# A change to a kernel

A Trainium2 kernel in raw Bass. Each change is traced through the code before it is run; then its result is given, and at the end why.

## The inputs

From the reference program:

~~~python
D_MODEL = 1024
BATCH = 1
SEQ = 512
DEPTH = 2
MEM_LEN = 256
SB_HEADS = 8
SB_HEAD_DIM = 64
SB_WIDTH = SB_HEADS * SB_HEAD_DIM
SB_BLOCK = 128
GDN_HEADS = 4
GDN_HEAD_DIM = 128
GDN_WIDTH = GDN_HEADS * GDN_HEAD_DIM
GDN_CHUNK = 64
CONV_WIDTH = 4
MIX_WIDTH = SB_WIDTH + GDN_WIDTH
OFF_SB = 3 * SB_WIDTH
OFF_GQKV = OFF_SB + 3 * GDN_WIDTH
OFF_GZ = OFF_GQKV + GDN_WIDTH
OFF_GA = OFF_GZ + GDN_HEADS
N_IN = OFF_GA + GDN_HEADS
XATTN_HEADS = 4
XATTN_HEAD_DIM = D_MODEL // XATTN_HEADS
D_FF = 2816
RMS_EPS = 1e-6
L2_EPS = 1e-6
F32 = jnp.float32
HEAD_DIM = 64
D_MIX = D_MODEL
N_HEADS_FOX = D_MIX // (2 * HEAD_DIM)
N_HEADS_DIL = D_MIX // (2 * HEAD_DIM)
D_FOX = N_HEADS_FOX * HEAD_DIM
D_DIL = N_HEADS_DIL * HEAD_DIM
N_IN_2 = 4 * D_FOX + N_HEADS_FOX + 4 * D_DIL
PLE_DIM = 256
ROPE_THETA = 500000.0
ROPE_DIM = HEAD_DIM // 4
DILATED_PATTERNS = ((128, 1), (512, 4), (2048, 16))
BLOCK = 128
EPS = 1e-6
NEG = -1e30
FORGET_BIAS_INIT = 3.0
_drawn_inputs = setup_inputs
def setup_inputs(seed=0):
    out = dict(first_inputs(seed))
    for name, value in second_inputs(seed + 1).items():
        if name != "x":
            out[name + "_2"] = value
    return out
def setup_inputs(seed=0):
    import zlib
    import numpy as np
    out = dict(_drawn_inputs(seed))
    spreads = {}
    factors = {'ffn1_norm': 4.939,
     'sb_out_norm': 4.295,
     'gdn_out_norm': 6.884,
     'xattn_norm': 8.0,
     'mem_norm': 8.0,
     'ffn2_norm': 7.545,
     'final_norm': 3.119,
     'norm_g_2': 3.229,
     'b_f_2': 47.808,
     'qk_norm_g_2': 5.925,
     'ple_norm_g_2': 12.395}
    for name, (base, spread) in spreads.items():
        noise = np.random.default_rng([zlib.crc32(name.encode()), seed]).standard_normal(out[name].shape)
        drawn = base * np.exp(spread * noise) if base else spread * noise
        out[name] = jnp.asarray(drawn.astype(out[name].dtype))
    for name, factor in factors.items():
        out[name] = (out[name] * factor).astype(out[name].dtype)
    return out
~~~

## The kernel

This version passes the check below. Parts that the changes do not touch are left out, as marked.

~~~python
from contextlib import ExitStack, contextmanager
import numpy as np
import concourse.bass as bass
from concourse import mybir
F32 = mybir.dt.float32
F32R = mybir.dt.float32r
I32 = mybir.dt.int32
ALU = mybir.AluOpType
ACT = mybir.ActivationFunctionType
AX = mybir.AxisListType
P = 128
D = 1024
S = 512
M = 256
DEPTH = 2
KC = D // P
TB = S // P
F = 2816
FC = F // P
EPS = 1e-6
# ... lines 21 to 23 left out
SB_HEADS, SB_DIM = 8, 64
GD_HEADS, GD_DIM = 4, 128
XA_HEADS, XA_DIM = 4, 256
HEADS2, DIM2 = 8, 64
ROPE_DIM, ROPE_THETA = 16, 500000.0
# ... lines 29 to 40 left out
    at, off = {}, 0
    for name, n in parts:
        at[name] = (off, n)
# ... lines 44 to 57 left out
        at, n = CON[name]
        c[:, at:at + n] = a
    r = np.arange(P)
    row, col = r[:, None], r[None, :]
# ... lines 62 to 69 left out
        at = CON["levels"][0] + n * P
# ... lines 71 to 75 left out
    inv = np.float32(ROPE_THETA) ** (-np.arange(half, dtype=np.float32) / np.float32(half))
# ... lines 77 to 89 left out
        at = CON["dilated"][0] + (TB - 1 - n) * P
# ... lines 91 to 94 left out
    def __init__(self, eng, sem, base=0):
        self.eng, self.sem, self.base, self.n = eng, sem, base, 0
# ... lines 97 to 100 left out
class Kernel:
    def __init__(self, nc, ctx):
        self.nc, self.ctx, self.scratch = nc, ctx, 0
        self.last_semaphores = ExitStack()
        sb = self.sbuf
        self.h = sb("h", [P, KC, S])
        self.xh = sb("x_hi", [P, KC, S], F32R)
        self.xl = sb("x_lo", [P, KC, S], F32R)
        self.raw = sb("slab_raw", [P, 2, SLAB])
        self.wh = sb("slab_hi", [P, 2, SLAB], F32R)
        self.wl = sb("slab_lo", [P, 2, SLAB], F32R)
        self.par = sb("params", [P, max(N_PAR1, N_PAR2)])
        self.con = sb("constants", [P, N_CON])
        self.ones = sb("ones", [P, P])
        self.fin = sb("final_gain", [P, KC])
        self.sumsq = sb("sum_of_squares", [P, S])
        self.ps = ctx.enter_context(nc.psum_tensor("banks", [P, 8, S], F32))
        self.loaded = [ctx.enter_context(nc.semaphore(f"slab_loaded_{j}")) for j in range(2)]
    def sbuf(self, name, shape, dt=F32, ctx=None):
        if ctx is not None:
            self.scratch += 1
            name = f"{name}_{self.scratch}"
        return (ctx or self.ctx).enter_context(self.nc.sbuf_tensor(name, shape, dt))
    def c(self, name, lo=0, n=None):
        at, size = CON[name]
        return self.con[:, at + lo:at + lo + (size - lo if n is None else n)]
    @contextmanager
    def phase(self, *names):
        nc = self.nc
        with ExitStack() as stack:
            sems = [stack.enter_context(nc.semaphore(n)) for n in names]
            with nc.Block() as block:
                yield block, sems
            self.last_semaphores.close()
            self.last_semaphores = stack.pop_all()
        nums = sorted(s.num for s in sems)
        runs = [[nums[0], nums[0] + 1]]
        for n in nums[1:]:
            if n == runs[-1][1]:
                runs[-1][1] = n + 1
            else:
                runs.append([n, n + 1])
        for a, b in runs:
            nc.gpsimd.sem_clear(range(a, b))
# ... lines 145 to 147 left out
    def project(self, tag, place, runs, norm=None):
        nc = self.nc
        base_pair, at, widths = place
        ps, raw, wh, wl = self.ps, self.raw, self.wh, self.wl
# ... lines 152 to 264 left out
    def slab_products(self, r, j, base=0, some=None, wait_x=None):
        nc, ps = self.nc, self.ps
        slot, b, part = j % 2, j // r.group, j % r.group
        xh, xl, cols = r.moving
        def w(at, n=P):
# ... lines 270 to 303 left out
    def norm_in_place(self, tag, a, gain):
        nc, ps = self.nc, self.ps
        with ExitStack() as ctx:
            sq = self.sbuf("squares", [P, 2, S], ctx=ctx)
            rstd = self.sbuf("rstd", [P, S], ctx=ctx)
            with self.phase(*(f"{tag}_{n}" for n in ("sq_ready", "sums", "total", "rstd_ready",
                                                     "y_ready"))) as (block, sems):
                sq_ready, sums, total, rstd_ready, y_ready = sems
# ... lines 312 to 328 left out
                def _(dve):
# ... lines 330 to 334 left out
                    dve.wait_ge(rstd_ready, 2)
# ... lines 336 to 343 left out
class InputNorm:
    def __init__(self, gain, loads=(), scratch=None):
        self.gain, self.loads, self.scratch = gain, loads, scratch
# ... lines 347 to 353 left out
    def sync(self, sp):
        landed = self.sems[0]
        for to, of in self.loads:
            sp.dma_start(to, of).then_inc(landed, 16)
    def tensor(self, pe):
        total = self.sems[1]
        self.k.nc.tensor.matmul(self.k.ps[:, 7, :], self.k.ones[:], self.k.sumsq[:], start=True, stop=True)             .then_inc(total, 1)
    def wait_x(self, c):
        self.k.nc.tensor.wait_ge(self.sems[5], c + 1)
    def scalar(self, act):
# ... lines 364 to 370 stand in the diff
            act.wait_ge(xn_ready, c + 1)
            nc.scalar.activation(self.k.xh[:, c, :], self.xn[:, c % 2, :], ACT.Copy).then_inc(hi_ready, 1)
    def vector(self, dve):
        landed, total, rstd_ready, xn_ready, hi_ready, lo_done = self.sems
        k, nc = self.k, self.k.nc
        def low(c):
            dve.wait_ge(hi_ready, c + 1)
            nc.vector.tensor_tensor(k.xl[:, c, :], self.xn[:, c % 2, :], k.xh[:, c, :].bitcast(F32),
                                    ALU.subtract).then_inc(lo_done, 1)
        if self.loads:
            dve.wait_ge(landed, 16 * len(self.loads))
        dve.wait_ge(rstd_ready, 2)
        for c in range(KC):
            if c >= 2:
                dve.wait_ge(lo_done, c - 1)
            nc.vector.scalar_tensor_tensor(out=self.xn[:, c % 2, :], in0=k.h[:, c, :],
                                           scalar=self.gain[:, c:c + 1], in1=self.rstd,
                                           op0=ALU.mult, op1=ALU.mult).then_inc(xn_ready, 1)
# ... lines 389 to 391 left out
class MemoryNorm:
    READY = 30
    def __init__(self, k, memT, gain, ctx):
        self.k, self.memT, self.gain = k, memT, gain
        self.mem = k.sbuf("memory", [P, KC, M], ctx=ctx)
        self.hi = k.sbuf("memory_hi", [P, KC, M], F32R, ctx=ctx)
        self.lo = k.sbuf("memory_lo", [P, KC, M], F32R, ctx=ctx)
        self.squares = k.sbuf("memory_squares", [P, KC, M], ctx=ctx)
        self.rstd = k.sbuf("memory_rstd", [P, M], ctx=ctx)
    def sync(self, sp, steps):
        sp.dma_start(self.mem[:], self.memT.rearrange("(c p) s -> p c s", p=P)).then_inc(steps, 16)
    def scalar(self, act, steps, s):
        nc = self.k.nc
        if s == 0:
            act.wait_ge(steps, 16)
# ... lines 407 to 413 stand in the diff
            act.wait_ge(steps, 20 + KC)
            nc.scalar.activation(self.hi[:], self.mem[:], ACT.Copy).then_inc(steps, 1)
    def tensor(self, pe, steps, s):
        if s == 1:
            pe.wait_ge(steps, 17)
# ... lines 419 to 421 left out
            mm.then_inc(steps, 1)
    def vector(self, dve, steps, s):
        nc = self.k.nc
        if s == 1:
            dve.wait_ge(steps, 20)
            for c in range(KC):
                nc.vector.scalar_tensor_tensor(out=self.mem[:, c, :], in0=self.mem[:, c, :],
                                               scalar=self.gain[:, c:c + 1], in1=self.rstd[:],
                                               op0=ALU.mult, op1=ALU.mult).then_inc(steps, 1)
        elif s == 2:
            dve.wait_ge(steps, 21 + KC)
            nc.vector.tensor_tensor(self.lo[:], self.mem[:], self.hi[:].bitcast(F32), ALU.subtract)               .then_inc(steps, 1)
class Run:
    def __init__(self, slabs, width, moving, evac, group=1, natural=False, extra=None, before=None,
                 side=None):
        self.side = side
        self.slabs, self.width, self.moving, self.evac = slabs, width, moving, evac
        self.group, self.natural, self.extra, self.before = group, natural, extra, before
# ... lines 440 to 448 left out
class CopyOut(Evacuation):
    def __init__(self, dest, cols=S, scale=None):
        self.dest, self.cols, self.scale = dest, cols, scale
    def vector(self, k, dve, job, nth, b, bank_free, aux_ready, chain):
        to, of = self.dest[:, bass.ds(job * 2, 2), 0:self.cols], k.ps[:, 2 * b:2 * b + 2, 0:self.cols]
# ... lines 454 to 458 left out
class NaturalOut(Evacuation):
    def __init__(self, dest, blocks):
        self.dest, self.blocks = dest, blocks
    def vector(self, k, dve, job, nth, b, bank_free, aux_ready, chain):
        src = k.ps[:, 2 * b:2 * b + self.blocks // 2, :].rearrange("p a (t c) -> p (a t) c", c=2 * P)
        k.nc.vector.tensor_copy(self.dest[:, :, bass.ds(job * 2 * P, 2 * P)], src).then_inc(bank_free, 1)
class AddOut(Evacuation):
    def __init__(self, chunks, scale, squares=None):
        self.chunks, self.scale, self.sq = chunks, scale, squares
# ... lines 468 to 486 left out
class SwigluOut(Evacuation):
    def __init__(self, hh, hl, silu, hid):
        self.hh, self.hl, self.silu, self.hid = hh, hl, silu, hid
# ... lines 490 to 492 left out
    def vector(self, k, dve, job, nth, b, bank_free, aux_ready, chain):
# ... lines 494 to 499 left out
        src = self.hid[:, b:b + 1, :]
# ... lines 501 to 503 left out
class GateOut(AddOut):
    def __init__(self):
        super().__init__(1, 1.0)
    def allocate(self, k, ctx):
        super().allocate(k, ctx)
        self.gate = k.sbuf("sigmoid_gate", [P, 2, S], ctx=ctx)
# ... lines 510 to 516 left out
    def vector(self, k, dve, job, nth, b, bank_free, aux_ready, chain):
# ... lines 518 to 523 left out
        nc.vector.tensor_tensor(h, h, self.gated[:, b:b + 1, :], ALU.add).then_inc(k.gate_added, 1)
# ... lines 525 to 528 left out
def split_input(k, tag, src_dram, hi, lo, buf, chunks):
    nc = k.nc
    with k.phase(f"{tag}_landed", f"{tag}_hi_ready") as (block, (landed, hi_ready)):
# ... lines 532 to 536 left out
        def _(act):
            act.wait_ge(landed, 16)
            for c in range(chunks):
                nc.scalar.activation(hi[:, c, :], buf[:, c, :], ACT.Copy).then_inc(hi_ready, 1)
# ... lines 541 to 545 left out
def build(nc, xT, memT, slabs, par1, par2, fin, con, pT, pos, out):
    with ExitStack() as ctx:
# ... lines 548 to 558 left out
        with nc.Fori(0, DEPTH) as layer:
            first_layer(k, layer, places(STREAM1, layer * (SLABS1 // 2)), memT, par1)
            k.settle()
        k.norm_in_place("final_norm", k.h, k.fin)
# ... lines 563 to 573 stand in the diff
    nc = k.nc
    with ExitStack() as ctx:
        sq = k.sbuf("x_squares", [P, 2, S], ctx=ctx)
        with k.phase("start_x", "start_constants", "start_hi", "start_split", "start_sq", "start_sums") \
# ... lines 578 to 590 left out
            def _(act):
                for j in range(2):
                    act.wait_ge(k.loaded[j], 16)
                    nc.scalar.activation(k.wh[:, j, :], k.raw[:, j, :], ACT.Copy).then_inc(hi_ready, 1)
# ... lines 595 to 600 left out
            def _(dve):
                nc.vector.memset(k.ones[:], 1.0)
                nc.vector.memset(k.sumsq[:], 0.0).then_inc(sums, 1)
                for j in range(2):
                    dve.wait_ge(hi_ready, j + 1)
                    nc.vector.tensor_tensor(k.wl[:, j, :], k.raw[:, j, :], k.wh[:, j, :].bitcast(F32),
                                            ALU.subtract).then_inc(split, 1)
# ... lines 608 to 623 left out
    at, n = table[name]
    return k.par[:, at:at + n]
def token_products(k, tag, w, out):
    nc, ps = k.nc, k.ps
    turned = ps[:, 1, 0:TB * 8].rearrange("p (t n) -> p t n", n=8)
    with ExitStack() as ctx:
        hi, lo = (k.sbuf(f"{tag}_{n}", [P, KC, P], F32R, ctx=ctx) for n in ("w_hi", "w_lo"))
        rows = k.sbuf(f"{tag}_rows", [8, S], ctx=ctx)
        with k.phase(*(f"{tag}_{n}" for n in ("zero", "w_hi", "w_lo", "ready", "rows", "turned"))) \
                as (block, (zeroed, hi_ready, lo_ready, ready, rows_ready, turned_ready)):
            wide = w.rearrange("p (k n) -> p k n", n=8)
# ... lines 635 to 664 left out
def ffn(k, tag, at, gain, loads=()):
# ... lines 666 to 677 left out
Z_COLS = 1280
def stick_breaking(k, place, qk, v, x, raw, z):
    nc, ps = k.nc, k.ps
    heads = SB_HEADS
    base_pair, at, widths = place
# ... lines 683 to 710 left out
                    def scores(h):
                        half = slice(64 * (h % 2), 64 * (h % 2) + 64)
                        if h >= 1:
                            pe.wait_ge(weights_ready, h)
                        for b in range(TB):
                            n = S - b * P
                            mm = nc.tensor.matmul(sc[:, KEY_AT[b]:KEY_AT[b] + n],
                                                  qk[half, 4 + h // 2, b * P:(b + 1) * P],
                                                  qk[half, h // 2, b * P:S], start=b != 3, stop=False,
                                                  skip_group_check=True)
                        mm.then_inc(z_ready, 1)
# ... lines 722 to 849 left out
def scaled_by_norm(k, tag, chunks, ones, width, gains, at, gates=None):
    nc, ps, n = k.nc, k.ps, len(chunks)
# ... lines 852 to 880 left out
                def low(c):
                    dve.wait_ge(hi_ready, c + 1)
                    nc.vector.tensor_tensor(k.xl[:, at + c, :], y[:, c % 2, :],
                                            k.xh[:, at + c, :].bitcast(F32), ALU.subtract) \
                      .then_inc(lo_ready, 1)
# ... lines 886 to 899 left out
UNITS = TB * GD_HEADS
CHUNK_W = GD_HEADS * P
def gdn_unit_norm(k, raw):
    nc, ps = k.nc, k.ps
# ... lines 904 to 930 left out
    nc, ps = k.nc, k.ps
    beta, gc, kend, bg, egl = (cols[n] for n in ("beta", "gc", "kend", "bg", "egl"))
    H = GD_HEADS
# ... lines 934 to 946 left out
                nc.tensor.matmul(ps[:, 1, 0:UNITS], k.c("cumul", 0, P), g[:], start=True, stop=True) \
# ... lines 948 to 1009 left out
                    nc.vector.tensor_tensor(a, a, k.c("cumul", 0, P).unsqueeze(1).broadcast_to([P, H, P]),
                                            ALU.mult)
# ... lines 1012 to 1017 left out
    nc, ps = k.nc, k.ps
    H = GD_HEADS
# ... lines 1020 to 1029 left out
        kb_ready, turned, products, turned_used, products_used, chain_sem, dt_ready, d_ready = sems
# ... lines 1031 to 1038 left out
                    nc.tensor.transpose(bank(b)[:, h, :], at(4, c, h), k.c("ident"))
                for h in range(H):
                    mm = nc.tensor.transpose(bank(b + 1)[:, h, :], at(8, c, h), k.c("ident"))
# ... lines 1042 to 1056 left out
                    mm = nc.tensor.transpose(bank(c)[:, h, :], dt[:, c * H + h, :], k.c("ident"))
# ... lines 1058 to 1088 left out
    nc, ps = k.nc, k.ps
    H = GD_HEADS
# ... lines 1091 to 1095 left out
        bt_ready, m1_ready, m1_copied, p_ready, updated = sems
# ... lines 1097 to 1149 left out
    nc, ps = k.nc, k.ps
    H = GD_HEADS
# ... lines 1152 to 1176 left out
def gdn_scan(k, qkt, qdec, u_all, wt, kend_n, egl, out, z):
    nc, ps = k.nc, k.ps
    H = GD_HEADS
    with ExitStack() as ctx:
        state = k.sbuf("state", [P, H, P], ctx=ctx)
        vn = k.sbuf("v_new", [P, 2, H, P], ctx=ctx)
        with k.phase("sc_ws", "sc_vn", "sc_o", "sc_ds", "sc_state", "sc_chain", "sc_out") \
                as (block, sems):
            ws_ready, vn_ready, o_ready, ds_ready, state_ready, chain_sem, out_done = sems
# ... lines 1186 to 1212 left out
            def _(dve):
                chain = Chain(dve, chain_sem)
# ... lines 1215 to 1240 left out
def gated_delta_rule(k, raw, z, ab):
    def big(name, ctx):
        return k.sbuf(name, [P, UNITS, P], ctx=ctx)
# ... lines 1244 to 1246 left out
    with ExitStack() as outer:
        cols = {n: k.sbuf(f"gdn_{n}", [P, UNITS], ctx=outer) for n in ("beta", "gc", "kend", "bg", "egl")}
# ... lines 1249 to 1263 left out
def mixer(k, at):
    x = (k.xh, k.xl, S)
    with ExitStack() as ctx:
# ... lines 1267 to 1269 left out
        with ExitStack() as inner:
            qk = k.sbuf("sb_qk", [P, 8, S], ctx=inner)
            v = k.sbuf("sb_v", [P, TB, S], ctx=inner)
            k.project("mix_in", at("sb_qk"), [Run(4, SLAB, x, CopyOut(qk)),
                                              Run(2, SLAB, x, NaturalOut(v, TB), natural=True)],
                      norm=InputNorm(par(k, PAR1, "mix_norm")))
            token_products(k, "ab", par(k, PAR1, "w_ab"), ab)
# ... lines 1277 to 1287 stand in the diff
        return KEY_AT[b] if causal else b * S
    def first(b):
        return b if causal else 0
# ... lines 1291 to 1331 stand in the diff
                        for c in range(2):
                            for b in range(nb):
                                mm = nc.tensor.matmul(ps[:, 6 + c, :], value(h, c, b),
                                                      pt[:, place(b):place(b) + S],
                                                      start=b == 0, stop=b == nb - 1)
                    else:
# ... lines 1338 to 1340 left out
                        for b in range(nb):
                            mm = nc.tensor.matmul(ps[half, 6 + h // 2 % 2, b * P:S], value(h, 0, b),
                                                  pt[:, place(b):place(b) + S - b * P],
                                                  start=b == 0, stop=b == nb - 1, skip_group_check=True)
                    mm.then_inc(o_ready, 1)
                z(0)
                z(1)
# ... lines 1348 to 1354 stand in the diff
            @block.scalar
# ... lines 1356 to 1387 stand in the diff
            def _(dve):
# ... lines 1389 to 1429 stand in the diff
                        dve.wait_ge(lo_ready, c - 1)
                    bank = 6 + c % 2
                    if gate is not None:
                        nc.vector.tensor_tensor(y[:, c % 2, :], ps[:, bank, :], gate[:, c, :], ALU.mult) \
                          .then_inc(y_ready, 1)
                    else:
                        nc.vector.tensor_copy(y[:, c % 2, :], ps[:, bank, :]).then_inc(y_ready, 1)
                def low(c):
                    dve.wait_ge(hi_ready, c + 1)
                    nc.vector.tensor_tensor(k.xl[:, at + c, :], y[:, c % 2, :],
# ... lines 1440 to 1460 stand in the diff
                for c in last:
                    low(c)
def cross_attention(k, at, memT):
    x = (k.xh, k.xl, S)
    with ExitStack() as ctx:
# ... lines 1466 to 1477 left out
        def scores(out, h, tb):
            for c in range(2):
                mm = k.nc.tensor.matmul(out, q[:, 2 * h + c, tb * P:(tb + 1) * P], kt[:, 2 * h + c, :],
                                        start=c == 0, stop=c == 1)
            return mm
        def value(h, c, b):
            return v[:, b, (2 * h + c) * P:(2 * h + c + 1) * P]
        attend(k, "xa", XA_HEADS, 2, scores, value, M // P, causal=False)
    k.project("xa_out", at("xa_out"), [Run(4, SLAB, (k.xh, k.xl, S), AddOut(2, 1.0))])
def first_layer(k, layer, at, memT, par1):
    ffn(k, "ffn1", at, par(k, PAR1, "ffn1_norm"), loads=[(k.par[:, 0:N_PAR1], par1[layer])])
# ... lines 1489 to 1495 stand in the diff
    with ExitStack() as ctx:
        pi = k.sbuf("positions", [P, S], I32, ctx=ctx)
        ang = k.sbuf("angle", [P, S], ctx=ctx)
        turns = k.sbuf("turns", [P, S], ctx=ctx)
        with k.phase("rp_in", "rp_chain", "rp_angle", "rp_sin") as (block, (landed, chain_sem, angle, sines)):
            @block.sync
            def _(sp):
                sp.dma_start(pi[:], pos.broadcast_to([P, S])).then_inc(landed, 16)
                sp.wait_ge(landed, 16)
            @block.vector
            def _(dve):
                chain = Chain(dve, chain_sem)
                dve.wait_ge(landed, 16)
                chain(nc.vector.tensor_copy(ang[:], pi[:]))
                chain(nc.vector.tensor_scalar(ang[:], ang[:], k.c("inv_freq"), None, ALU.mult))
                chain(nc.vector.tensor_scalar(turns[:], ang[:], 1.0 / (2 * np.pi), None, ALU.mult))
                chain(nc.vector.tensor_scalar(turns[:], turns[:], MAGIC, None, ALU.add))
                chain(nc.vector.tensor_scalar(turns[:], turns[:], -MAGIC, None, ALU.add))
                for c in (C1, C2, C3):
                    chain(nc.vector.scalar_tensor_tensor(out=ang[:], in0=turns[:], scalar=-c, in1=ang[:],
# ... lines 1516 to 1521 stand in the diff
            @block.scalar
            def _(act):
                act.wait_ge(angle, 1)
                nc.scalar.activation(sin, ang[:], ACT.Sin).then_inc(sines, 1)
                nc.scalar.activation(cos, ang[:], ACT.Sin, scale=0.5).then_inc(sines, 1)
def qk_norm(k, tag, qk, gains, rope=None):
    nc, ps = k.nc, k.ps
    with ExitStack() as ctx:
        sq = k.sbuf("qk2_squares", [P, 8, S], ctx=ctx)
        with k.phase(*(f"{tag}_{n}" for n in ("sq", "sum", "log", "rstd", "y", "rot", "t", "c"))) \
                as (block, sems):
            sq_ready, sum_ready, log, rstd, y_ready, rot, t_ready, c_ready = sems
            @block.scalar
            def _(act):
# ... lines 1536 to 1542 left out
                for c in range(8):
                    act.wait_ge(log, c + 1)
                    nc.scalar.activation(sq[:, c, :], sq[:, c, :], ACT.Exp, scale=-0.5).then_inc(rstd, 1)
# ... lines 1546 to 1557 left out
            def _(dve):
                for c in range(8):
                    dve.wait_ge(rstd, c + 1)
# ... lines 1561 to 1563 left out
                if rope:
                    cos, sin = rope
                    for c in range(8):
                        dve.wait_ge(rot, c + 1)
                        nc.vector.tensor_tensor(sq[:, c, :], ps[:, c, :], sin, ALU.mult).then_inc(t_ready, 1)
                        nc.vector.tensor_tensor(qk[:, c, :], qk[:, c, :], cos, ALU.mult).then_inc(c_ready, 1)
                    for c in range(8):
# ... lines 1571 to 1633 stand in the diff
    gains = par(k, PAR2, "qk_g")
    with ExitStack() as ctx:
        dqk, fqk = (k.sbuf(n, [P, 8, S], ctx=ctx) for n in ("dil_qk", "fox_qk"))
# ... lines 1637 to 1643 stand in the diff
            norm=InputNorm(par(k, PAR2, "norm_g"), loads=[(k.par[:, 0:N_PAR2], par2[layer])]))
# ... lines 1645 to 1659 stand in the diff
        with ExitStack() as inner:
            buf = k.sbuf("embedding", [P, 2, S], ctx=inner)
            split_input(k, "ple", pT[layer].rearrange("(c p) s -> p c s", p=P), ph, pl, buf[:], 2)
        k.project("gate", at("gate"), [Run(KC, GSLAB, x, GateOut(), extra=(ph, pl))],
                  norm=InputNorm(par(k, PAR2, "ple_norm_g")))
# ... lines 1665 to 1668 left out
def ffn_slabs(w_in, w_out):
    gate, up = w_in[:, :F], w_in[:, F:]
# ... lines 1671 to 1675 left out
def lay_out(i):
# ... lines 1677 to 1681 left out
    par2 = np.zeros((DEPTH, P, N_PAR2), np.float32)
    def fill(to, table, name, a):
        at, n = table[name]
# ... lines 1685 to 1693 left out
        for name, src in (("ffn1_norm", "ffn1_norm"), ("mix_norm", "mix_norm"),
                          ("xattn_norm", "xattn_norm"), ("mem_norm", "mem_norm"),
                          ("ffn2_norm", "ffn2_norm"), ("sb_out_norm", "sb_out_norm"),
                          ("gdn_out_norm", "gdn_out_norm")):
# ... lines 1698 to 1702 left out
    fox = HEADS2 * DIM2
# ... lines 1704 to 1717 left out
    at = 0
# ... lines 1719 to 1737 left out
~~~

## The check

Each version is built for the chip and then run in the instruction-level simulator with its race detector on. The run must end, and the outputs must be finite and agree with the reference within bounds. A version can fail by a data race, a semaphore race, a deadlock, NaN or inf, wrong values, a read of memory that it has not written, or a refusal by the build. The simulator fills memory that was never written with NaN and refuses most reads of bytes that still belong to an earlier tile.

## Change 1, to the kernel above

~~~diff
--- before.py
+++ after.py
@@ -364,7 +364,8 @@
         landed, total, rstd_ready, xn_ready, hi_ready, lo_done = self.sems
         nc, rstd = self.k.nc, self.rstd
         act.wait_ge(total, 1)
-        nc.scalar.activation(rstd, self.k.ps[:, 7, :], ACT.Ln, scale=1.0 / D, bias=EPS)           .then_inc(rstd_ready, 1)
+        nc.scalar.activation(rstd, self.k.ps[:, 7, :], ACT.Ln, scale=1.0 / D, bias=EPS) \
+          .then_inc(rstd_ready, 1)
         act.wait_ge(rstd_ready, 1)
         nc.scalar.activation(rstd, rstd, ACT.Exp, scale=-0.5).then_inc(rstd_ready, 1)
         for c in range(KC):
@@ -407,7 +408,8 @@
             nc.scalar.activation(self.squares[:], self.mem[:], ACT.Square).then_inc(steps, 1)
         elif s == 1:
             act.wait_ge(steps, 18)
-            nc.scalar.activation(self.rstd[:], self.k.ps[:, 6, 0:M], ACT.Ln, scale=1.0 / D, bias=EPS)               .then_inc(steps, 1)
+            nc.scalar.activation(self.rstd[:], self.k.ps[:, 6, 0:M], ACT.Ln, scale=1.0 / D, bias=EPS) \
+              .then_inc(steps, 1)
             act.wait_ge(steps, 19)
             nc.scalar.activation(self.rstd[:], self.rstd[:], ACT.Exp, scale=-0.5).then_inc(steps, 1)
         elif s == 2:
@@ -563,11 +565,12 @@
         masks = CON["strict"][0]
         assert CON["levels"][0] == masks + P and CON["levels"][1] + P == 2 * S
         cos, sin = k.con[:, masks:masks + S], k.con[:, masks + S:masks + 2 * S]
-        rope_tables(k, pos, cos, sin)
+        tables = BiasTables(k, ctx)
+        rope_tables(k, pos, cos, sin, tables)
         k.settle()
         with nc.Fori(0, DEPTH) as layer:
             at = places(STREAM2, layer * (SLABS2 // 2) + DEPTH * SLABS1 // 2)
-            second_layer(k, layer, at, par2, pT, cos, sin)
+            second_layer(k, layer, at, par2, pT, cos, sin, tables)
             k.settle()
         finish(k, out)
 def start(k, xT, fin, con):
@@ -1277,11 +1280,11 @@
             stick_breaking(k, at("gdn"), qk, v, x, raw, z)
         gated_delta_rule(k, raw, z[:], ab)
     k.project("mix_out", at("mix_out"), [Run(4, SLAB, x, AddOut(2, 1.0))])
-def attend(k, tag, heads, kinds, scores, value, key_blocks, causal, gate=None, row_bias=None,
-           column_bias=None, mask=None, table=None, at=0):
+def attend(k, tag, heads, kinds, scores, value, key_blocks, causal, gate=None, bias=None, at=0):
     nc, ps = k.nc, k.ps
     units = heads * TB
     wide = kinds == 2
+    nb = TB if causal else key_blocks
     def blocks(tb):
         return tb + 1 if causal else key_blocks
     def place(b):
@@ -1291,41 +1294,53 @@
     cols = Z_COLS if causal else key_blocks * S
     turned = ps[:, 3:6, :].rearrange("p a s -> p (a s)")
     chunks = heads * 2 if wide else heads // 2
-    biased = row_bias is not None or table is not None
-    ops = 0 if not biased else (2 if mask is not None else 1)
+    B = 3
     with ExitStack() as ctx:
-        zs = k.sbuf("scores", [P, 2, S], ctx=ctx) if biased else None
-        prob = k.sbuf("weights", [P, 2, S], ctx=ctx)
+        prob = k.sbuf("weights", [P, B, S], ctx=ctx)
         pt = k.sbuf("weights_turned", [P, Z_COLS], ctx=ctx)
         y = k.sbuf("attended", [P, 2, S], ctx=ctx)
-        mx = k.sbuf("row_max", [P, 2], ctx=ctx)
-        nm = k.sbuf("minus_row_max", [P, 2], ctx=ctx)
-        sm = k.sbuf("row_sum", [P, 2], ctx=ctx)
-        ri = k.sbuf("row_scale", [P, 2], ctx=ctx)
-        names = ("z", "biased", "max", "neg", "exp", "inv", "p", "t", "pt", "o", "y", "hi", "lo", "gate")
+        mx, nm, sm, ri = (k.sbuf(n, [P, B], ctx=ctx) for n in ("row_max", "minus_row_max", "row_sum",
+                                                               "row_scale"))
+        names = ("z", "max", "neg", "exp", "inv", "p", "t", "pt_first", "pt_rest", "o", "y", "hi", "lo",
+                 "gate")
         with k.phase(*(f"{tag}_{n}" for n in names)) as (block, sems):
-            (z_ready, biased_s, max_ready, neg_ready, exp_done, inv_ready, p_ready, t_ready, pt_ready,
+            (z_ready, max_ready, neg_ready, exp_done, inv_ready, p_ready, t_ready, pt_first, pt_rest,
              o_ready, y_ready, hi_ready, lo_ready, gate_ready) = sems
+            def col(a, u):
+                return a[:, u % B:u % B + 1]
+            def due(u):
+                h = u // TB
+                if wide:
+                    return range(max(2 * h - 2, 0), 2 * h)
+                return range(h // 2 - 1, h // 2) if h >= 2 and h % 2 == 0 else ()
+            def due_low(u):
+                return due(u - TB) if u % TB == 0 and u >= TB else ()
             @block.tensor
             def _(pe):
                 def z(u):
                     h, tb = divmod(u, TB)
-                    if u >= 3:
-                        pe.wait_ge(exp_done, u - 2)
-                    scores(ps[:, u % 3, 0:blocks(tb) * P], h, tb).then_inc(z_ready, 1)
+                    if u >= B:
+                        pe.wait_ge(exp_done, u - B + 1)
+                    out = ps[:, u % 3, 0:blocks(tb) * P]
+                    mm = scores(out, h, tb)
+                    if bias is not None:
+                        mm = bias(out, h, tb)
+                    mm.then_inc(z_ready, 1)
                 def turn(u):
                     h, tb = divmod(u, TB)
                     pe.wait_ge(p_ready, u + 1)
                     if tb == 0 and h >= 1:
-                        pe.wait_ge(pt_ready, h)
+                        pe.wait_ge(pt_first, h)
+                    if tb == (1 if causal else 0) and h >= 1:
+                        pe.wait_ge(pt_rest, h)
                     for b in range(blocks(tb)):
                         to = place(b) + (tb - first(b)) * P
                         mm = nc.tensor.transpose(turned[:, to:to + P],
-                                                 prob[:, u % 2, b * P:(b + 1) * P], k.c("ident"))
+                                                 prob[:, u % B, b * P:(b + 1) * P], k.c("ident"))
                     mm.then_inc(t_ready, 1)
                 def out(h):
-                    pe.wait_ge(pt_ready, h + 1)
-                    nb = TB if causal else key_blocks
+                    pe.wait_ge(pt_first, h + 1)
+                    pe.wait_ge(pt_rest, h + 1)
                     if wide:
                         if h >= 1:
                             pe.wait_ge(y_ready, 2 * h)
@@ -1348,7 +1363,7 @@
                 for u in range(units):
                     if u + 2 < units:
                         z(u + 2)
-                    if u % TB == 0 and u > 0:
+                    if u % TB == 1 and u > TB:
                         out(u // TB - 1)
                     turn(u)
                 out(heads - 1)
@@ -1356,32 +1371,36 @@
             def _(act):
                 if gate is not None:
                     nc.scalar.activation(gate, gate, ACT.Silu).then_inc(gate_ready, 1)
+                def exp(u):
+                    n = blocks(u % TB) * P
+                    act.wait_ge(neg_ready, u + 1)
+                    if u >= B:
+                        act.wait_ge(t_ready, u - B + 1)
+                    nc.scalar.activation(prob[:, u % B, 0:n], ps[:, u % 3, 0:n], ACT.Exp, bias=col(nm, u),
+                                         accum_out=col(sm, u)).then_inc(exp_done, 1)
+                def scale(u):
+                    a = prob[:, u % B, 0:blocks(u % TB) * P]
+                    act.wait_ge(inv_ready, u + 1)
+                    nc.scalar.activation(a, a, ACT.Copy, scale=col(ri, u)).then_inc(p_ready, 1)
+                def copy_first(h):
+                    act.wait_ge(t_ready, (h + 1) * TB)
+                    if h >= 1:
+                        act.wait_ge(o_ready, h)
+                    nc.scalar.activation(pt[:, 0:S], turned[:, 0:S], ACT.Copy).then_inc(pt_first, 1)
                 def high(c):
                     act.wait_ge(y_ready, c + 1)
                     nc.scalar.activation(k.xh[:, at + c, :], y[:, c % 2, :], ACT.Copy).then_inc(hi_ready, 1)
+                exp(0)
                 for u in range(units):
-                    h, tb = divmod(u, TB)
-                    n = blocks(tb) * P
-                    src = zs[:, u % 2, 0:n] if biased else ps[:, u % 3, 0:n]
-                    act.wait_ge(neg_ready, u + 1)
-                    if u >= 2:
-                        act.wait_ge(t_ready, u - 1)
-                    nc.scalar.activation(prob[:, u % 2, 0:n], src, ACT.Exp, bias=nm[:, u % 2:u % 2 + 1],
-                                         accum_out=sm[:, u % 2:u % 2 + 1]).then_inc(exp_done, 1)
-                    if tb == 0 and h >= 1:
-                        act.wait_ge(t_ready, u)
-                        if h >= 2:
-                            act.wait_ge(o_ready, h - 1)
-                        nc.scalar.activation(pt[:, 0:cols], turned[:, 0:cols], ACT.Copy).then_inc(pt_ready, 1)
-                    if tb == 2:
-                        if wide and h >= 1:
-                            high(2 * h - 2)
-                            high(2 * h - 1)
-                        elif not wide and h >= 2 and h % 2 == 0:
-                            high(h // 2 - 1)
-                act.wait_ge(t_ready, units)
-                act.wait_ge(o_ready, heads - 1)
-                nc.scalar.activation(pt[:, 0:cols], turned[:, 0:cols], ACT.Copy).then_inc(pt_ready, 1)
+                    if u + 1 < units:
+                        exp(u + 1)
+                    scale(u)
+                    if u % TB == 0 and u >= TB:
+                        copy_first(u // TB - 1)
+                    if u % TB == 3:
+                        for c in due(u):
+                            high(c)
+                copy_first(heads - 1)
                 for c in range(chunks - (2 if wide else 1), chunks):
                     high(c)
             @block.vector
@@ -1389,41 +1408,24 @@
                 if gate is not None:
                     dve.wait_ge(gate_ready, 1)
                 def top(u):
-                    h, tb = divmod(u, TB)
-                    n = blocks(tb) * P
-                    src = ps[:, u % 3, 0:n]
                     dve.wait_ge(z_ready, u + 1)
-                    if biased:
-                        if u >= 2:
-                            dve.wait_ge(exp_done, u - 1)
-                        a = zs[:, u % 2, 0:n]
-                        if table is not None:
-                            nc.vector.tensor_tensor(a, src, table[:, S - n:S], ALU.add).then_inc(biased_s, 1)
-                        else:
-                            nc.vector.scalar_tensor_tensor(out=a, in0=src, scalar=row_bias(h, tb),
-                                                           in1=column_bias(h, n), op0=ALU.add,
-                                                           op1=ALU.add).then_inc(biased_s, 1)
-                        dve.wait_ge(biased_s, ops * u + 1)
-                        if mask is not None:
-                            d = zs[:, u % 2, n - P:n]
-                            nc.vector.tensor_tensor(d, d, mask, ALU.add).then_inc(biased_s, 1)
-                            dve.wait_ge(biased_s, ops * u + 2)
-                        src = a
-                    nc.vector.tensor_reduce(mx[:, u % 2:u % 2 + 1], src, AX.X, ALU.max).then_inc(max_ready, 1)
+                    nc.vector.tensor_reduce(col(mx, u), ps[:, u % 3, 0:blocks(u % TB) * P], AX.X, ALU.max) \
+                      .then_inc(max_ready, 1)
                     dve.wait_ge(max_ready, u + 1)
-                    if u >= 2:
-                        dve.wait_ge(exp_done, u - 1)
-                    nc.vector.tensor_scalar(nm[:, u % 2:u % 2 + 1], mx[:, u % 2:u % 2 + 1], -1.0, None,
-                                            ALU.mult).then_inc(neg_ready, 1)
-                def scale(u):
-                    n = blocks(u % TB) * P
+                    if u >= B:
+                        dve.wait_ge(exp_done, u - B + 1)
+                    nc.vector.tensor_scalar(col(nm, u), col(mx, u), -1.0, None, ALU.mult) \
+                      .then_inc(neg_ready, 1)
+                def invert(u):
                     dve.wait_ge(exp_done, u + 1)
-                    nc.vector.reciprocal(ri[:, u % 2:u % 2 + 1], sm[:, u % 2:u % 2 + 1]) \
-                      .then_inc(inv_ready, 1)
-                    dve.wait_ge(inv_ready, u + 1)
-                    a = prob[:, u % 2, 0:n]
-                    nc.vector.tensor_scalar(a, a, ri[:, u % 2:u % 2 + 1], None, ALU.mult) \
-                      .then_inc(p_ready, 1)
+                    if u >= B:
+                        dve.wait_ge(p_ready, u - B + 1)
+                    nc.vector.reciprocal(col(ri, u), col(sm, u)).then_inc(inv_ready, 1)
+                def copy_rest(h):
+                    dve.wait_ge(t_ready, (h + 1) * TB)
+                    if h >= 1:
+                        dve.wait_ge(o_ready, h)
+                    nc.vector.tensor_copy(pt[:, S:cols], turned[:, S:cols]).then_inc(pt_rest, 1)
                 def take(c):
                     dve.wait_ge(o_ready, c // 2 + 1 if wide else 2 * c + 2)
                     if c >= 2:
@@ -1440,21 +1442,21 @@
                                             k.xh[:, at + c, :].bitcast(F32), ALU.subtract) \
                       .then_inc(lo_ready, 1)
                 top(0)
+                top(1)
                 for u in range(units):
-                    h, tb = divmod(u, TB)
-                    if u + 1 < units:
-                        top(u + 1)
-                    scale(u)
-                    if tb == 1 and wide and h >= 1:
-                        take(2 * h - 2)
-                        take(2 * h - 1)
-                    if tb == 1 and not wide and h >= 2 and h % 2 == 0:
-                        take(h // 2 - 1)
-                    if tb == 3 and wide and h >= 1:
-                        low(2 * h - 2)
-                        low(2 * h - 1)
-                    if tb == 3 and not wide and h >= 2 and h % 2 == 0:
-                        low(h // 2 - 1)
+                    invert(u)
+                    if u + 2 < units:
+                        top(u + 2)
+                    if u % TB == 0 and u >= TB:
+                        copy_rest(u // TB - 1)
+                    for c in due_low(u):
+                        low(c)
+                    if u % TB == 2:
+                        for c in due(u):
+                            take(c)
+                copy_rest(heads - 1)
+                for c in due_low(units):
+                    low(c)
                 last = range(chunks - (2 if wide else 1), chunks)
                 for c in last:
                     take(c)
@@ -1489,7 +1491,7 @@
     mixer(k, at)
     cross_attention(k, at, memT)
     ffn(k, "ffn2", at, par(k, PAR1, "ffn2_norm"))
-def rope_tables(k, pos, cos, sin):
+def rope_tables(k, pos, cos, sin, tables):
     nc = k.nc
     MAGIC = 12582912.0
     C1, C2, C3 = 6.28125, 1.9350051879882812e-03, 3.0199e-07
@@ -1516,6 +1518,7 @@
                                                          op0=ALU.mult, op1=ALU.add))
                 chain(nc.vector.tensor_scalar(ang[:], ang[:], 3.14159, -3.14159, ALU.min, ALU.max))
                 nc.vector.tensor_scalar(ang[:], ang[:], 1.0, None, ALU.mult).then_inc(angle, 1)
+                tables.make(k, dve, chain)
                 dve.wait_ge(sines, 2)
                 chain(nc.vector.tensor_tensor(cos, cos, cos, ALU.mult))
                 nc.vector.tensor_scalar(cos, cos, -2.0, 1.0, ALU.mult, ALU.add)
@@ -1571,63 +1574,70 @@
                         dve.wait_ge(t_ready, c + 1)
                         dve.wait_ge(c_ready, c + 1)
                         nc.vector.tensor_tensor(qk[:, c, :], qk[:, c, :], sq[:, c, :], ALU.add)
-def forget_gates(k, f, crow, nrow):
+ROWS = 32 + HEADS2
+def forget_gates(k, f, key_sum, query_sum):
     nc, ps = k.nc, k.ps
     H = HEADS2
     with ExitStack() as ctx:
-        y = k.sbuf("forget_y", [P, TB, H], ctx=ctx)
+        y = k.sbuf("forget_y", [P, TB, ROWS], ctx=ctx)
         e = k.sbuf("forget_e", [P, TB, H], ctx=ctx)
-        with k.phase("fg_dve", "fg_act", "fg_soft", "fg_cols", "fg_cols_out", "fg_rows", "fg_out") \
-                as (block, sems):
-            dve_done, act_done, soft_ready, cols_ready, cols_out, rows_ready, rows_out = sems
+        high = k.sbuf("forget_high", [ROWS, S], F32R, ctx=ctx)
+        with k.phase("fg_dve", "fg_act", "fg_soft", "fg_rows") as (block, sems):
+            dve_done, act_done, soft_ready, rows_ready = sems
             @block.vector
             def _(dve):
                 chain = Chain(dve, dve_done)
                 bias = par(k, PAR2, "b_f").unsqueeze(1).broadcast_to([P, TB, H])
-                chain(nc.vector.tensor_tensor(y[:], f[:], bias, ALU.add))
-                chain(nc.vector.tensor_scalar(y[:], y[:], -1.0, None, ALU.mult))
-                chain(nc.vector.tensor_scalar(e[:], y[:], 40.0, None, ALU.min))
+                a = y[:, :, 0:H]
+                chain(nc.vector.memset(y[:], 0.0))
+                chain(nc.vector.tensor_tensor(a, f[:], bias, ALU.add))
+                chain(nc.vector.tensor_scalar(a, a, -1.0, None, ALU.mult))
+                chain(nc.vector.tensor_scalar(e[:], a, 40.0, None, ALU.min))
                 dve.wait_ge(act_done, 2)
-                nc.vector.tensor_tensor(y[:], y[:], e[:], ALU.max).then_inc(soft_ready, 1)
-                dve.wait_ge(cols_ready, 1)
-                nc.vector.tensor_scalar(nrow[:], ps[:, 0, 0:TB * H].rearrange("p (t h) -> p t h", h=H),
-                                        -1.0, None, ALU.mult).then_inc(cols_out, 1)
-                dve.wait_ge(rows_ready, H)
-                for h in range(0, H, 2):
-                    nc.vector.tensor_copy(crow[:, h, :], ps[:, h, :])
+                chain(nc.vector.tensor_tensor(a, a, e[:], ALU.max))
+                nc.vector.tensor_copy(y[:, :, 32:ROWS], a).then_inc(soft_ready, 1)
+                dve.wait_ge(rows_ready, 1)
+                chain(nc.vector.tensor_copy(key_sum[0:32], ps[0:32, 0, :]))
+                chain(nc.vector.tensor_copy(high[32:ROWS], ps[32:ROWS, 0, :]))
+                chain(nc.vector.tensor_tensor(key_sum[32:ROWS], ps[32:ROWS, 0, :],
+                                              high[32:ROWS].bitcast(F32), ALU.subtract))
+                nc.vector.tensor_scalar(query_sum[:], key_sum[:].bitcast(F32), -1.0, None, ALU.mult)
             @block.scalar
             def _(act):
-                act.wait_ge(dve_done, 3)
+                act.wait_ge(dve_done, 4)
                 nc.scalar.activation(e[:], e[:], ACT.Exp).then_inc(act_done, 1)
                 act.wait_ge(act_done, 1)
                 nc.scalar.activation(e[:], e[:], ACT.Ln, bias=1.0).then_inc(act_done, 1)
-                for h in range(1, H, 2):
-                    act.wait_ge(rows_ready, h + 1)
-                    nc.scalar.activation(crow[:, h, :], ps[:, h, :], ACT.Copy)
             @block.tensor
             def _(pe):
                 pe.wait_ge(soft_ready, 1)
-                for tb in range(TB):
-                    for j in range(tb + 1):
-                        mm = nc.tensor.matmul(ps[:, 0, tb * H:(tb + 1) * H],
-                                              k.c("cumul", 0, P) if j == tb else k.ones[:], y[:, j, :],
-                                              start=j == 0, stop=j == tb)
-                mm.then_inc(cols_ready, 1)
-                pe.wait_ge(cols_out, 1)
-                for h in range(H):
-                    for j in range(TB):
-                        mm = nc.tensor.matmul(ps[:, h, j * P:S], y[:, j, h:h + 1].broadcast_to([P, P]),
-                                              k.c("cumul", 0, S - j * P), start=j == 0, stop=j == TB - 1,
-                                              skip_group_check=True)
-                    mm.then_inc(rows_ready, 1)
-def second_layer(k, layer, at, par2, pT, cos, sin):
+                for j in range(TB):
+                    mm = nc.tensor.matmul(ps[0:ROWS, 0, j * P:S], y[:, j, :], k.c("cumul", 0, S - j * P),
+                                          start=j == 0, stop=j == TB - 1, skip_group_check=True)
+                mm.then_inc(rows_ready, 1)
+class BiasTables:
+    def __init__(self, k, ctx):
+        self.ident = k.sbuf("identity", [P, P], F32R, ctx=ctx)
+        self.causal = k.sbuf("causal", [P, P], F32R, ctx=ctx)
+        self.pick = k.sbuf("pick_head", [ROWS, HEADS2], F32R, ctx=ctx)
+        self.dil_hi, self.dil_lo = (k.sbuf(n, [P, S], F32R, ctx=ctx) for n in ("dilated_hi", "dilated_lo"))
+    def make(self, k, dve, chain):
+        nc = k.nc
+        chain(nc.vector.tensor_copy(self.ident[:], k.c("ident")))
+        chain(nc.vector.tensor_copy(self.causal[:], k.c("causal")))
+        chain(nc.vector.tensor_tensor(self.pick[:], k.c("ident")[0:ROWS, 0:HEADS2],
+                                      k.c("ident")[0:ROWS, 32:ROWS], ALU.add))
+        chain(nc.vector.tensor_copy(self.dil_hi[:], k.c("dilated")))
+        chain(nc.vector.tensor_tensor(self.dil_lo[:], k.c("dilated"), self.dil_hi[:].bitcast(F32),
+                                      ALU.subtract))
+def second_layer(k, layer, at, par2, pT, cos, sin, tables):
     x = (k.xh, k.xl, S)
     def attention(qk, v):
         def scores(out, h, tb):
             half = slice(64 * (h % 2), 64 * (h % 2) + 64)
             n = (tb + 1) * P
             return k.nc.tensor.matmul(out, qk[half, h // 2, tb * P:n], qk[half, 4 + h // 2, 0:n],
-                                      start=True, stop=True)
+                                      start=True, stop=False, skip_group_check=True)
         def value(h, c, b):
             return v[:, b, h * DIM2:(h + 1) * DIM2]
         return scores, value
@@ -1637,7 +1647,6 @@
         dv, fv = (k.sbuf(n, [P, TB, S], ctx=ctx) for n in ("dil_v", "fox_v"))
         dg, fg = (k.sbuf(n, [P, 4, S], ctx=ctx) for n in ("dil_gate", "fox_gate"))
         f = k.sbuf("forget", [P, TB, HEADS2], ctx=ctx)
-        nrow = k.sbuf("minus_sum", [P, TB, HEADS2], ctx=ctx)
         k.project("in", at("fox_qk"), [run for qk, v, g in ((fqk, fv, fg), (dqk, dv, dg)) for run in (
             Run(4, SLAB, x, CopyOut(qk)), Run(2, SLAB, x, NaturalOut(v, TB), natural=True),
             Run(2, SLAB, x, CopyOut(g)))],
@@ -1645,15 +1654,24 @@
         token_products(k, "forget", par(k, PAR2, "w_f"), f)
         qk_norm(k, "fox_norm", fqk, [gains[:, 0:1], gains[:, 1:2]])
         qk_norm(k, "dil_norm", dqk, [gains[:, 2:3], gains[:, 3:4]], rope=(cos, sin))
-        with ExitStack() as inner:
-            crow = k.sbuf("forget_sum", [P, HEADS2, S], ctx=inner)
-            forget_gates(k, f, crow, nrow)
-            scores, value = attention(fqk, fv)
-            attend(k, "fox", HEADS2, 1, scores, value, TB, causal=True, gate=fg[:],
-                   row_bias=lambda h, tb: nrow[:, tb, h:h + 1], column_bias=lambda h, n: crow[:, h, 0:n],
-                   mask=k.c("causal"))
+        key_sum, query_sum = (k.sbuf(n, [ROWS, S], F32R, ctx=ctx) for n in ("key_sum", "query_sum"))
+        forget_gates(k, f, key_sum, query_sum)
+        def add(out, left, right):
+            return k.nc.tensor.matmul(out, left, right, start=False, stop=True, skip_group_check=True)
+        def fox_bias(out, h, tb):
+            n = (tb + 1) * P
+            pick = tables.pick[:, h:h + 1]
+            add(out, query_sum[:, tb * P:n], pick.broadcast_to([ROWS, n]))
+            add(out, pick.broadcast_to([ROWS, P]), key_sum[:, 0:n])
+            return add(out[:, n - P:n], tables.ident[:], tables.causal[:])
+        def dil_bias(out, h, tb):
+            n = (tb + 1) * P
+            add(out, tables.ident[:], tables.dil_hi[:, S - n:S])
+            return add(out, tables.ident[:], tables.dil_lo[:, S - n:S])
+        scores, value = attention(fqk, fv)
+        attend(k, "fox", HEADS2, 1, scores, value, TB, causal=True, gate=fg[:], bias=fox_bias)
         scores, value = attention(dqk, dv)
-        attend(k, "dil", HEADS2, 1, scores, value, TB, causal=True, gate=dg[:], table=k.c("dilated"), at=4)
+        attend(k, "dil", HEADS2, 1, scores, value, TB, causal=True, gate=dg[:], bias=dil_bias, at=4)
     k.project("out", at("out"), [Run(4, SLAB, x, AddOut(2, 1.0))])
     with ExitStack() as ctx:
         ph, pl = (k.sbuf(n, [P, 2, S], F32R, ctx=ctx) for n in ("embedding_hi", "embedding_lo"))
~~~

### Trace

1. The diff in order.
   - `InputNorm.scalar` and `MemoryNorm.scalar`: line breaks only.
   - Stream 2 setup: new `tables`, passed to `rope_tables` and `second_layer`.
   - `attend`: `B = 3` slots for `prob`, `mx`, `nm`, `sm`, `ri`. `zs` is gone and the bias is now added by matmuls. The probability scaling moves to ACT. The copy of `turned` splits into ACT `copy_first` (0:S) and DVE `copy_rest` (S:cols). `out`, `take`, `high` and `low` are rescheduled.
   - `rope_tables`: `tables.make` goes between `angle` and `sines`.
   - `forget_gates`: `y` becomes 40 wide, with one group into `ps[0:40, 0]`, then `key_sum` and `query_sum`.
   - `second_layer`: `fox_bias` and `dil_bias`.

2. Stream 2 setup. Does `make` read constants that `cos` and `sin` overwrite? The overlay starts at `strict` and is 2*S wide. The assert places `levels` at `masks + P` and makes `CON["levels"][1] + P == 2 * S`, so the overlay is exactly those two tables. `ident`, `causal` and `dilated` lie outside it, so the ACT Sin writes do not meet these reads. `make` writes only new tiles, and each op goes through `chain`. `pick[r,h]` is 1 at r=h and r=32+h, with both inputs starting at partition 0.

3. Score banks. `z(u)` writes bank u%3 after `exp_done >= u-2`, that is exp(u-3). For u=3 this is exp_done 1, and exp(0) followed neg(0), which followed the bank 0 reduce. Both readers are done. At u=31 it is exp_done 29, exp(28), the same slot.

4. Small slots. Reduce(3) overwrites `mx` slot 0 in iteration 1, after invert(1) waited for exp_done 2. Is neg(0) finished then? exp(0) required neg_ready 1, so it is. neg(3) waits exp_done 1. `sm` slot 0: exp(3) waits t_ready 1; turn(0) needed p_ready 1, scale(0) needed inv_ready 1, so the reciprocal has read the slot. `ri` slot 0: invert(3) waits p_ready 1. `prob` slot 0: the same t_ready 1. The in-place scale(u) is ordered after exp(u), since inv_ready u+1 follows exp_done u+1.

5. Turned weights. Can DVE still read what PE rewrites? In the causal case, tb=0 writes only key block 0, bank 3, after pt_first >= h. Key blocks 1 to 3 first appear from tb=1 on, after pt_rest >= h. The `KEY_AT` line is left out, but `start=b != 3` and four runs totalling 1280 columns fit block 0 alone in the first 512. For cross attention tb=0 writes both blocks, and the conditional `1 if causal else 0` puts both waits there. ACT reads bank 3 and DVE banks 4 and 5, so the two copies do not share a bank.

6. `pt`. copy_first(h) and copy_rest(h) wait o_ready h for h>=1, so out(h-1) has finished reading. out(h) waits for both counters at h+1, and turn waits keep the PSUM source until copied.

7. Deadlock, at u=4 and u=5. PE: z(6) needs exp_done 4, turn(4) needs p_ready 5 and pt_first 1. ACT iteration 4: exp(5) needs neg_ready 6 from DVE iteration 3 and t_ready 3, then scale(4), then copy_first(0) with t_ready 4. turn(3) needed p_ready 4, already given. DVE iteration 4: top(6) needs z(6), which precedes turn(4), then copy_rest(0). In cross attention turn(4) waits pt_rest 1, and that copy depends only on z(6) and turn(3). PE then reaches out(0) before turn(5). DVE take(0) at iteration 6 follows top(8), whose z(8) follows out(0) and turn(5); scale(5) and invert(5) are earlier. No cycle.

8. Output chunks, wide (4 heads, 16 units). Takes 0,1 at DVE 6; highs at ACT 7; lows at DVE 8. Takes 2,3 at 10 wait lo_ready 1 and 2, already issued. Lows 2,3 come at 12; `due_low(16)` gives 4,5. Last takes 6,7 wait lo_ready 5 and 6 and o_ready 4; out(3) waits y_ready 6, met by takes 0..5. Narrow (8 heads, 32 units): take 0,1,2 at 10, 18, 26, highs at 11, 19, 27, lows at 12, 20, 28; `due(28)` has odd h and is empty; take(3) needs lo_ready 2. The narrow bank-reuse wait of `out` is in left-out lines.

9. `forget_gates`. Chain counts: memset 1, add 2, negate 3, min 4, and ACT waits dve_done 4. ACT gives act_done 2, then the max is chained and the copy increments soft_ready. Columns 8..31 are zeroed by the memset, so `y[:, j, :]` is fully written. The product writes rows 0..39. Are all rows of `key_sum` written before the negate? 0:32 and 32:40, both chained. `high` rows 0..31 are unwritten but never read. Rows h hold the rounded sum, rows 32+h the remainder. Each op has at most one PSUM input and starts at partition 0 or 32.

10. Bias value. The old form was -C[query] + C[key] + mask. `query_sum` against `pick` gives -C[query] over all columns; `pick` broadcast to 128 against `key_sum` gives C[key]. The third matmul adds `causal` to the last 128 columns only, as the old `d` slice did. Shapes: K=40, M=128, N=n up to 512, one bank. Hi plus lo preserves precision; the same holds for the dilated pair. A -inf mask times zero would give NaN; the mask lines are left out, and nothing printed shows an infinity.

11. PSUM flags. Scores open with `start=True` over all n columns, setting the bits; each `add` has `start=False`, so it accumulates as the Trainium skill's PSUM page states, whatever the stop flag. Nothing else starts a group in that bank before exp. z_ready hangs on the last add; the skill's TensorE page says matmuls complete in program order.

12. Operand legality. Both operands of each `add` are F32R, all written as F32R by DVE. The stride-0 F32R pick has even counts; the Trainium skill does not say it is refused. ACT Copy takes a `[P,1]` scale, which the activation page allows.

13. Semaphores and space. `attend` still has 14 names. `crow` (16 KiB), `zs` (4 KiB) and `nrow` go; tables add about 5 KiB, sums 4 KiB, `prob` 2 KiB, so fox attention shrinks, while dilated attention, which never held `crow`, grows by about 7 KiB. The other stream 2 phases except `forget_gates` grow by about 5 KiB; left-out sizes prevent a total.

14. Weighing: no unordered access or cycle was found. The riskiest new access is PE rewriting `turned` banks 4 and 5 while DVE copies them, closed by `pe.wait_ge(pt_rest, h)`. Residual doubt is the builder's view of broadcast F32R operands and mixed-dtype groups. The forecast is a pass.

Verdict before the run: it passes the check (chance of passing: 77 in 100).

### Result

The version failed with a data race.

~~~text
PsumBankConflict: PSUM bank conflict (core 0): PE WRITE(banks) and the earlier PE WRITE(banks) both use PSUM bank 1, partitions 0-31, and nothing orders them: the earlier instruction is PE instruction #12336 and engine PE is only synchronized with PE instructions through #12328. PSUM collision: two Tensor Engine matmuls from different row tiles (stationary operands at SBUF partitions 64 and 0, tiling mode 64x128) write the same PSUM bank quadrant (partitions 0-127 and 0-127) without ordering. The PE array runs different row tiles of one tiling mode concurrently; on trn2 this is NRT error 1004 (PSUM_COLLISION) at 4 or more fp32 columns per matmul and silently wrong sums at 1-2 columns.
Prior Instruction I-8389 :  PE Matmult wait:S[fox_exp]>=2 out=[dt.float32@banks_set+512:[[4096, 128], [1, 128]]] in=[dt.float32@fox_qk_78_set+264192:[[4096, 64], [1, 128]], dt.float32@fox_qk_78_set+262144:[[4096, 64], [1, 128]]] start_tensor_calc=True stop_tensor_calc=False tile_size=(64, 128) tile_position=(64, 0) 
Current Instruction I-8390 :  PE Matmult out=[dt.float32@banks_set+512:[[4096, 128], [1, 128]]] in=[dt.float32r@pick_head_71_set+1:[[8, 40], [0, 128]], dt.float32r@query_sum_92_set:[[512, 40], [1, 128]]] start_tensor_calc=False stop_tensor_calc=True tile_size=(64, 128) tile_position=(0, 0) 
~~~

## Trying a fix

The message names two TensorE writes to bank 1, partitions 0-31, with nothing ordering them. I-8389 is an odd-head score: `half` is partitions 64 to 127, so its tile is (64, 128) at (64, 0). I-8390 is the first `add` of `fox_bias`: `query_sum` and `pick` have `ROWS` = 40 partitions from 0, giving the same tiling mode at (0, 0). The change set this off by accumulating 40-row bias products onto those scores; both `pick` products have the slip. Queue order does not separate different row tiles of one tiling mode in one bank and quadrant. A repair needs a completion wait or bias products outside that mode. Zero rows up to 128 give the latter without another semaphore. The products with `tables.ident`, including `dil_bias`, already have 128 rows.

~~~diff
--- before.py
+++ after.py
@@ -1580,5 +1580,5 @@
     H = HEADS2
     with ExitStack() as ctx:
-        y = k.sbuf("forget_y", [P, TB, ROWS], ctx=ctx)
+        y = k.sbuf("forget_y", [P, TB, P], ctx=ctx)
         e = k.sbuf("forget_e", [P, TB, H], ctx=ctx)
         high = k.sbuf("forget_high", [ROWS, S], F32R, ctx=ctx)
@@ -1598,5 +1598,5 @@
                 nc.vector.tensor_copy(y[:, :, 32:ROWS], a).then_inc(soft_ready, 1)
                 dve.wait_ge(rows_ready, 1)
-                chain(nc.vector.tensor_copy(key_sum[0:32], ps[0:32, 0, :]))
+                chain(nc.vector.tensor_copy(key_sum[:], ps[:, 0, :]))
                 chain(nc.vector.tensor_copy(high[32:ROWS], ps[32:ROWS, 0, :]))
                 chain(nc.vector.tensor_tensor(key_sum[32:ROWS], ps[32:ROWS, 0, :],
@@ -1613,5 +1613,5 @@
                 pe.wait_ge(soft_ready, 1)
                 for j in range(TB):
-                    mm = nc.tensor.matmul(ps[0:ROWS, 0, j * P:S], y[:, j, :], k.c("cumul", 0, S - j * P),
+                    mm = nc.tensor.matmul(ps[:, 0, j * P:S], y[:, j, :], k.c("cumul", 0, S - j * P),
                                           start=j == 0, stop=j == TB - 1, skip_group_check=True)
                 mm.then_inc(rows_ready, 1)
@@ -1620,5 +1620,5 @@
         self.ident = k.sbuf("identity", [P, P], F32R, ctx=ctx)
         self.causal = k.sbuf("causal", [P, P], F32R, ctx=ctx)
-        self.pick = k.sbuf("pick_head", [ROWS, HEADS2], F32R, ctx=ctx)
+        self.pick = k.sbuf("pick_head", [P, HEADS2], F32R, ctx=ctx)
         self.dil_hi, self.dil_lo = (k.sbuf(n, [P, S], F32R, ctx=ctx) for n in ("dilated_hi", "dilated_lo"))
     def make(self, k, dve, chain):
@@ -1626,6 +1626,6 @@
         chain(nc.vector.tensor_copy(self.ident[:], k.c("ident")))
         chain(nc.vector.tensor_copy(self.causal[:], k.c("causal")))
-        chain(nc.vector.tensor_tensor(self.pick[:], k.c("ident")[0:ROWS, 0:HEADS2],
-                                      k.c("ident")[0:ROWS, 32:ROWS], ALU.add))
+        chain(nc.vector.tensor_tensor(self.pick[:], k.c("ident")[:, 0:HEADS2],
+                                      k.c("ident")[:, 32:ROWS], ALU.add))
         chain(nc.vector.tensor_copy(self.dil_hi[:], k.c("dilated")))
         chain(nc.vector.tensor_tensor(self.dil_lo[:], k.c("dilated"), self.dil_hi[:].bitcast(F32),
@@ -1655,5 +1655,5 @@
         qk_norm(k, "fox_norm", fqk, [gains[:, 0:1], gains[:, 1:2]])
         qk_norm(k, "dil_norm", dqk, [gains[:, 2:3], gains[:, 3:4]], rope=(cos, sin))
-        key_sum, query_sum = (k.sbuf(n, [ROWS, S], F32R, ctx=ctx) for n in ("key_sum", "query_sum"))
+        key_sum, query_sum = (k.sbuf(n, [P, S], F32R, ctx=ctx) for n in ("key_sum", "query_sum"))
         forget_gates(k, f, key_sum, query_sum)
         def add(out, left, right):
@@ -1662,6 +1662,6 @@
             n = (tb + 1) * P
             pick = tables.pick[:, h:h + 1]
-            add(out, query_sum[:, tb * P:n], pick.broadcast_to([ROWS, n]))
-            add(out, pick.broadcast_to([ROWS, P]), key_sum[:, 0:n])
+            add(out, query_sum[:, tb * P:n], pick.broadcast_to([P, n]))
+            add(out, pick.broadcast_to([P, P]), key_sum[:, 0:n])
             return add(out[:, n - P:n], tables.ident[:], tables.causal[:])
         def dil_bias(out, h, tb):
~~~

Every bias product now uses all 128 partitions, leaving no second 64-row tile among the products of one score block in the bank. The widened `y` is zero beyond column 39, so the product gives zeros in its rows beyond 39, the whole `key_sum` and `query_sum` are written, and `pick` adds nothing. Chain counts stay. `forget_y` grows by 1408 bytes per partition, less than the removed `crow` leaves. Remaining risks are the detector's treatment of the mode change and a later fault in values or order that this one hid; a pass is more likely. Chance of passing: 77 in 100.

The patched version passed the check.

The pass bears out the cause: with 128-row bias products the detector finds no collision and the values agree. It does not separate the hunks, and the patched version was not run on a chip. The patch cures the fault without another wait or semaphore, and keeps the matmul-added bias and every overlap the change introduced. It gives up only the 40-row tiles, for zero rows. The try named too few repairs: copies of the sum and `pick` rows in the partition half of the head's score, used from that half, would also keep each score and its `pick` products in one row tile.

## Why change 1 failed

Different row tiles of one tiling mode may run at once, so software must order their writes to one PSUM bank and quadrant. The rule comes from the message and the Trainium skill's PSUM page. Before the change, each score block of `second_layer` was one matmul, and the bank's next score write waited on `exp_done`.

A chip would be harmed too: the skill measured error 1004 at 4 or more fp32 columns, and this write has more. This kernel on a chip: not run.

The trace in hindsight. Step 11 went wrong. It accepted "matmuls complete in program order" as enough for several writes into one bank, and never set the start partitions of the two stationary operands side by side. The Trainium skill does state that order on its TensorE page, but its PSUM page makes an exception for different row tiles, and the two pages have to be read together.

Step 10 had K = 40 in hand and step 12 checked dtype, stride and scale, so neither compared the bias rows with `64 * (h % 2)`. Putting h = 0 and h = 1 through `scores` and the first `add` would have shown two row tiles on one bank.

Step 14 therefore ranked the `turned` banks as the riskiest access; that suspicion was properly closed by `pt_rest`, but it was not the main one. Step 9's account of which rows hold the sums holds, and the patched version builds on it.

To carry over. When a change adds matmuls that write a PSUM bank, to the same columns or to others, write down start partition and K of every stationary operand, here for both head parities; unordered writes from different row tiles of one tiling mode to one bank and quadrant can collide despite queue order.
